# A change to a kernel

A Trainium2 kernel in raw Bass. Each change is traced through the code before it is run; then its result is given, and at the end why.

## The inputs

From the reference program:

~~~python
D_MODEL = 1024
BATCH = 1
SEQ = 512
DEPTH = 2
GRID_W = 64
CTX_LEN = 256
HEAD_DIM = 64
N_Q_HEADS = 8
N_KV_HEADS = 2
Q_GROUP = N_Q_HEADS // N_KV_HEADS
ATTN_W = N_Q_HEADS * HEAD_DIM
KV_W = N_KV_HEADS * HEAD_DIM
POOL_WINDOWS = (2, 4, 8, 16)
N_POOL_GROUPS = len(POOL_WINDOWS)
POOL_W = D_MODEL // 2
POOL_GROUP_W = POOL_W // N_POOL_GROUPS
CONV_W = D_MODEL // 2
CONV_K = 31
N_BRANCHES = 3
Q_END = ATTN_W
K_END = Q_END + KV_W
V_END = K_END + KV_W
P_END = V_END + POOL_W
C_END = P_END + 2 * CONV_W
IN_W = C_END + N_BRANCHES * D_MODEL
D_FF = -(-8 * D_MODEL // (3 * 256)) * 256
Q_BLOCK = 128
ROPE_THETA = 10000.0
EPS = 1e-6
kernel_name = 'hybrid_gqa_pool_conformer_prefix_dit'
_drawn_inputs = setup_inputs
def setup_inputs(seed: int = 0) -> dict:
    key = jax.random.key(seed)
    ks = jax.random.split(key, 32)
    f32 = jnp.float32
    D = D_MODEL
    def nrm(k, shape, scale):
        return jax.random.normal(k, shape, f32) * scale
    return {
        'x': nrm(ks[0], (BATCH, SEQ, D), 1.0),
        'c': nrm(ks[1], (BATCH, D), 1.0),
        'ctx': nrm(ks[2], (BATCH, CTX_LEN, D), 1.0),
        'c_ctx': nrm(ks[3], (D,), 1.0),
        'w_ada': nrm(ks[4], (DEPTH, D, 6 * D), 0.5 * D ** -0.5),
        'b_ada': nrm(ks[5], (DEPTH, 6 * D), 0.01),
        'g_pre1': 1.0 + nrm(ks[6], (DEPTH, D), 0.05),
        'g_post1': 1.0 + nrm(ks[7], (DEPTH, D), 0.05),
        'g_pre2': 1.0 + nrm(ks[8], (DEPTH, D), 0.05),
        'g_post2': 1.0 + nrm(ks[9], (DEPTH, D), 0.05),
        'w_in': nrm(ks[10], (DEPTH, D, IN_W), D ** -0.5),
        'q_norm': 1.0 + nrm(ks[11], (DEPTH, HEAD_DIM), 0.05),
        'k_norm': 1.0 + nrm(ks[12], (DEPTH, HEAD_DIM), 0.05),
        'w_attn_o': nrm(ks[13], (DEPTH, ATTN_W, D), ATTN_W ** -0.5),
        'pool_w': nrm(ks[14], (DEPTH, N_POOL_GROUPS, POOL_GROUP_W, POOL_GROUP_W), POOL_GROUP_W ** -0.5),
        'pool_scale': 1.0 + nrm(ks[15], (DEPTH, POOL_W), 0.05),
        'w_pool_o': nrm(ks[16], (DEPTH, POOL_W, D), POOL_W ** -0.5),
        'conv_dw': nrm(ks[17], (DEPTH, CONV_K, CONV_W), CONV_K ** -0.5),
        'conv_b': nrm(ks[18], (DEPTH, CONV_W), 0.01),
        'conv_ln_g': 1.0 + nrm(ks[19], (DEPTH, CONV_W), 0.05),
        'conv_ln_b': nrm(ks[20], (DEPTH, CONV_W), 0.01),
        'w_conv_o': nrm(ks[21], (DEPTH, CONV_W, D), CONV_W ** -0.5),
        'w_out': nrm(ks[22], (DEPTH, D, D), D ** -0.5),
        'w_ffn_in': nrm(ks[23], (DEPTH, D, 2 * D_FF), D ** -0.5),
        'w_ffn_out': nrm(ks[24], (DEPTH, D_FF, D), D_FF ** -0.5),
    }
def setup_inputs(seed=0):
    import zlib
    import numpy as np
    out = dict(_drawn_inputs(seed))
    spreads = {}
    factors = {'ctx': 4.27,
     'b_ada': 2.752,
     'g_post1': 2.727,
     'g_post2': 2.798,
     'q_norm': 8.0,
     'k_norm': 8.0,
     'pool_scale': 3.311,
     'conv_b': 8.0,
     'conv_ln_g': 4.166,
     'conv_ln_b': 28.013}
    for name, (base, spread) in spreads.items():
        noise = np.random.default_rng([zlib.crc32(name.encode()), seed]).standard_normal(out[name].shape)
        drawn = base * np.exp(spread * noise) if base else spread * noise
        out[name] = __import__('jax').numpy.asarray(drawn.astype(out[name].dtype))
    for name, factor in factors.items():
        out[name] = (out[name] * factor).astype(out[name].dtype)
    return out
~~~

## The kernel

This version passes the check below. Parts that the changes do not touch are left out, as marked.

~~~python
from contextlib import ExitStack, contextmanager
import numpy as np
import concourse.bass as bass
from concourse import mybir
F32 = mybir.dt.float32
F32R = mybir.dt.float32r
ACT = mybir.ActivationFunctionType
ALU = mybir.AluOpType
AX = mybir.AxisListType
P = 128
D = 1024
KT = D // P
CTX, LAT = 256, 512
T = CTX + LAT
LAYERS = 2
# ... lines 16 to 19 left out
BR = 4
TAPS = 31
# ... lines 22 to 26 left out
RING = 4
RAW = 2
ADA = 48
S_K, S_V, S_Q, S_CONV, S_P0, S_POOL, S_P1, S_P2, S_OUT, S_FF = 0, 2, 4, 8, 16, 32, 40, 56, 72, 80
FF_IN, FF_OUT = [], []
_s = S_FF
for _n in GROUPS:
    FF_IN.append(_s)
    FF_OUT.append(_s + 2 * _n)
# ... lines 36 to 44 stand in the diff
V_LG, V_LB = V_CB + BR, V_CB + 2 * BR
NV = V_LB + BR
C_ID, C_ONE, C_BLK, C_ROT, C_EDGE, C_COS, C_SIN = 0, 128, 256, 384, 512, 576, 576 + T
NC = C_SIN + T
GC, GL = HALF, HALF + CTX + HALF
# ... lines 50 to 62 left out
def build(nc, io, known):
    noted, strides = {}, {}
    old_marks, old_strides = known
    class Tally:
        def __init__(self, name):
            self.name, self.sem, self.n = name, ctx.enter_context(nc.semaphore(name)), 0
            self.start, self.key, self.i = None, None, None
            tallies[name] = self
        def up(self, *name):
            self.n += 1
            if name:
                assert name not in noted, name
                noted[name] = (self.name, self.n, self.key)
            return self.sem, 1
        def ago(self, back=0):
            v = self.n - back
            if self.key is None:
                return self.sem, max(v, 1)
            return self.sem, self.i * old_strides.get((self.key, self.name), 0) + max(v, 1)
    tallies = {}
    def seen(*name, i=None, back=0):
        if name not in old_marks:
            assert not old_marks, name
            return tallies["rounded"].sem, 1
        tally, value, key = old_marks[name]
        if key is None or i is None:
            assert key is None or back == 0, name
            return tallies[tally].sem, value
        stride = old_strides[(key, tally)]
        return tallies[tally].sem, i * stride + (value - back * stride)
# ... lines 93 to 108 left out
    with ctx:
        def sb(name, shape, dt=F32):
            return ctx.enter_context(nc.sbuf_tensor(name, [P] + shape, dt))
# ... lines 112 to 119 left out
        x, pt0h, pt0l, cg, cacc, ct, ml = overlay(
            "region_x", 4 * BR * (GW + CW) + 32,
            [("x", [KT, T], F32)],
            [("pt0h", [6, LAT], F32R), ("pt0l", [6, LAT], F32R)],
            [("conv_in", [BR, GW], F32), ("conv_acc", [BR, CW], F32)],
            [("conv_norm", [BR, T], F32)],
# ... lines 126 to 147 left out
        ada_raw = sb("ada_raw", [2, KT * P])
        t1, t2, t3 = (sb(n, [800]) for n in ("t1", "t2", "t3"))
# ... lines 150 to 155 stand in the diff
        ps = ctx.enter_context(nc.psum_tensor("ps", [P, 8, 512], F32))
        psf = ps[:].rearrange("p b n -> p (b n)")
        A = [psf[:, 0:1024], psf[:, 1024:2048]]
# ... lines 159 to 164 stand in the diff
        def sem(name):
# ... lines 166 to 175 stand in the diff
        act_out = Tally("act_out")
        dve_tmp = Tally("dve_tmp")
# ... lines 178 to 184 left out
        def at(w, c0, c1):
            return w[:, 256 + c0:256 + c1]
        def units(ly):
            out, b = [], 0
            for h in range(HEADS):
                for q0, nq, nk in ([(CTX, 4, T)] + ([(0, 2, CTX)] if ly == 0 else [])):
# ... lines 191 to 202 stand in the diff
                src = io["w"][s] if i is None else io["w"][bass.ds(i * RING + s, 1)].rearrange(
# ... lines 204 to 216 stand in the diff
                    pat = [slab_blocks((s + k) % SLABS) for k in range(RING)]
                    n = 0
# ... lines 219 to 221 left out
                    if n >= 2 and s >= RAW:
                        with sp.Fori(0, n) as i:
                            for k in range(RING):
                                load(s + k, pat[k], i)
                        s += RING * n
# ... lines 227 to 238 stand in the diff
            with pool.Fori(0, LAYERS * SLABS // RING) as i:
                for k in range(RING):
                    pool.wait_ge(rounded.sem, i * RING + (k + 1))
                    nc.gpsimd.tensor_tensor(wl[:, k, :], raw[:, k % RAW, :], wh[:, k, :],
                                            ALU.subtract).then_inc(split, 1)
        @block.tensor
# ... lines 245 to 251 stand in the diff
                last_use[w] = name
            def gemm(out, slabs, xh, xl, cols, i=None, k_ready=None, start_k=0, n_k=None):
                kt = 0
                n_k = sum(nb for _, nb in slabs)
                for s, nb in slabs:
                    pe.wait_ge(split, s + 1 if i is None else i * RING + (s + 1))
                    for b in range(nb):
                        if k_ready is not None:
                            pe.wait_ge(*k_ready(kt))
                        for n, (w, m) in enumerate(((wh, xh), (wh, xl), (wl, xh))):
                            for c0, c1, _ in cols:
                                ins = nc.tensor.matmul(
                                    at(out, c0, c1), w[:, s % RING, b * P:(b + 1) * P], m[:, kt, c0:c1],
# ... lines 265 to 285 stand in the diff
            def n_cols(k):
# ... lines 287 to 294 stand in the diff
                cols, full = chunks(lo), chunks(0)
# ... lines 296 to 303 stand in the diff
                    if n == "v":
                        take("B", "vt", ly)
                        pe.wait_ge(*seen("vcopy", ly))
                        for k in range(6):
                            ins = nc.tensor.transpose(at(B, k * P, (k + 1) * P), t1[:, k * P:(k + 1) * P], ident)
# ... lines 309 to 315 stand in the diff
                    if name in "kv":
                        s = s0 + (S_K if name == "k" else S_V)
                        gemm(A[w], [(s, 4), (s + 1, 4)], hh, hl, full,
# ... lines 319 to 328 stand in the diff
                us = units(ly)
                def scores(u):
                    h, q0, nk, q, nq, b = us[u]
                    take(u % 2, "scores", ly, u)
                    if u == 0:
                        pe.wait_ge(*seen("tile", ly, "k"))
                    if q == 0:
                        pe.wait_ge(*seen("tile", ly, f"q{h // 2}"))
                    ks = [(0, CTX), (CTX, T)] if nk == T else [(0, CTX)]
                    for part in range(2):
                        for c0, c1 in ks:
                            ins = nc.tensor.matmul(
                                at(A[u % 2], c0, c1), qs[:, h, q0 + q * P:q0 + (q + 1) * P],
                                kk[:, 2 * (h // 4) + part, c0:c1], start=(part == 0), stop=(part == 1))
                    ins.then_inc(*pe_done.up("scores", ly, u))
                def transposes(u):
                    h, q0, nk, q, nq, b = us[u]
                    take("B", "pt", ly, u)
                    pe.wait_ge(*seen("normed", ly, u))
# ... lines 348 to 373 stand in the diff
                    gemm(A[0], [(s, 8)], hh, hl, cols)
                    take(1, "cval", ly, j)
# ... lines 376 to 384 left out
                def branch_loop(b, xh, xl, ready):
                    for w in range(2):
                        take(w, "gate" if w == 0 else "value", ly, b, 1)
                    pe.wait_ge(*ready)
                    with repeat(pe, KT // 2, ly, "branch", b) as i:
# ... lines 390 to 396 stand in the diff
                del last_use[0], last_use[1]
                for n, (kind, g) in enumerate(POOL_ORDER):
# ... lines 399 to 402 left out
                    else:
                        take(1, "pout", ly, g)
                        gemm(A[1], [(s, 1)], dh[:].rearrange("p (a t) -> p a t", a=1),
                             dl[:].rearrange("p (a t) -> p a t", a=1), cols,
                             k_ready=lambda k: seen("dl", ly, g))
# ... lines 408 to 417 left out
                del last_use[0], last_use[1]
# ... lines 419 to 430 stand in the diff
                for g, nf in enumerate(GROUPS):
# ... lines 432 to 444 left out
                    for j in range(KT):
                        take(j % 2, "ffo", ly, g, j)
                        gemm(A[j % 2], [(s + j, nf)], midh, midl, cols,
                             k_ready=(lambda k: seen("midl", ly, g, k % 2, i=k // 2)) if j == 0 else None)
# ... lines 449 to 456 stand in the diff
            nxt = [0]
            total = LAYERS * SLABS
            def round_slab(s, i=None):
                nb = slab_blocks(s % SLABS) if s >= RING else 8
                if i is None:
                    act.wait_ge(w_loaded[s % RAW], 16 * (s // RAW + 1))
                    if s >= RING:
                        act.wait_ge(used, s - RING + 1)
# ... lines 465 to 479 left out
            def sq_in(st, lo, x_ready):
                for k in range(KT):
                    act.wait_ge(*x_ready(k))
                    if k >= 2:
                        act.wait_ge(*seen("sqadd", *st, k - 2))
                    nc.scalar.activation(ns[:, 4 + k % 2, lo:T], x[:, k, lo:T],
                                         ACT.Square).then_inc(*act_tmp.up("sq", *st, k))
            def root(buf, *name):
                act.wait_ge(*seen("var", *name))
                nc.scalar.activation(buf, buf, ACT.Sqrt).then_inc(*act_tmp.up("rs", *name))
# ... lines 490 to 496 left out
            act.dma_start(cvec[:], io["c"]).then_inc(const_loaded, 16)
# ... lines 498 to 504 stand in the diff
                s0 = ly * SLABS
# ... lines 506 to 512 stand in the diff
                prev = None
                for n, name in enumerate(["k", "v", "q0", "q1", "q2", "q3"]):
                    w, l0 = A[n % 2], (0 if name in "kv" else lo)
# ... lines 516 to 518 left out
                    if name == "v":
                        nc.scalar.activation(t1[:, 0:T], at(w, 0, T), ACT.Copy).then_inc(
# ... lines 521 to 546 left out
                us = units(ly)
                act.wait_ge(*seen("tile", ly, "q3"))
                if ly:
                    act.wait_ge(x_stored, 16 * KT)
                def o_out(b, h, q0, nq):
                    act.wait_ge(*seen("pv", ly, b))
# ... lines 553 to 558 stand in the diff
                        act.wait_ge(*seen("negmax", ly, u))
                        if u >= 2:
                            act.wait_ge(*seen("pt", ly, u - 2))
                        nc.scalar.activation(pr[:, u % 2, 0:nk], at(A[u % 2], 0, nk), ACT.Exp,
                                             bias=ust[:, 1, u % 8:u % 8 + 1], scale=HD ** -0.5,
                                             accum_out=ust[:, 2, u % 8:u % 8 + 1]).then_inc(
                            *act_out.up("free", "scores", ly, u))
                    if 1 <= u <= len(us):
                        h, q0, nk, q, nq, b = us[u - 1]
                        act.wait_ge(*seen("pt", ly, u - 1))
                        if q == 0 and b >= 2:
                            act.wait_ge(*seen("pv", ly, b - 2))
                        ph = (pt0h, pt1h)[b % 2]
# ... lines 572 to 580 stand in the diff
                        *act_hi.up("oh", ly, j))
                for j in range(BR):
# ... lines 583 to 585 left out
                    nc.scalar.activation(t1[:, lo:T], at(A[0], lo, T), ACT.Tanh, scale=0.5).then_inc(
                        *act_out.up("free", "cgate", ly, j))
# ... lines 588 to 595 stand in the diff
                            act.wait_ge(*seen("free", "value", ly, b, c, i=i, back=1))
                            tt = (t1, t3)[c]
                            nc.scalar.activation(tt[:, lo:T], at(A[0], lo, T), ACT.Tanh, scale=0.5).then_inc(
                                *act_out.up("free", "gate", ly, b, c))
                            round_slab(s + 2 * c + 1 + RING - 1, i)
                            if b == 2:
                                act.wait_ge(*seen("macc", ly, c, i=i))
                                nc.scalar.activation(mh[:, bass.ds(i * 2 + c, 1), lo:T].rearrange("p a t -> p (a t)"),
                                                     acc[:, bass.ds(i * 2 + c, 1), lo:T].rearrange("p a t -> p (a t)"),
                                                     ACT.Copy).then_inc(*act_hi.up("mh", ly, c))
# ... lines 606 to 611 stand in the diff
                        act.wait_ge(*(seen("dev", ly, g - 1) if g else seen("pads", ly)))
                        for c0, c1, s in cols:
# ... lines 614 to 675 left out
                def y_out(j, w, scale, st):
                    if j >= 2:
                        act.wait_ge(*seen("yadd", ly, st, j - 2))
                    nc.scalar.activation((t1, t2)[j % 2][:, lo:T], at(w, lo, T), ACT.Square,
                                         scale=scale).then_inc(*act_tmp.up("ysq", ly, st, j))
                    nc.scalar.activation(acc[:, j, lo:T], at(w, lo, T), ACT.Copy, scale=scale).then_inc(
                        *act_out.up("free", "out", ly, j))
                for j in range(KT):
                    result_of(s0 + S_OUT + j)
                    if j == 0:
# ... lines 686 to 692 stand in the diff
                h_high(ly, "pre2", lo, 3 * KT)
                for g, nf in enumerate(GROUPS):
                    s = s0 + FF_IN[g]
                    with repeat(act, nf // 2, ly, "ffin", g) as i:
                        for c in range(2):
# ... lines 698 to 700 left out
                            nc.scalar.activation(t1[:, lo:T], at(A[0], lo, T), ACT.Tanh, scale=0.5).then_inc(
# ... lines 702 to 730 left out
        def _(dve):
            eng_name[id(dve)] = "dve"
            v = nc.vector
            def link(ins, tally, *name):
                ins.then_inc(*tally.up(*name))
                dve.wait_ge(*tally.ago())
# ... lines 737 to 773 left out
            def residual(ly, st, lo, which):
                dve.wait_ge(*seen("rs", ly, st))
                for k in range(KT):
                    for c0, c1, s in chunks(lo):
                        ins = v.scalar_tensor_tensor(
# ... lines 779 to 781 left out
                        ins.then_inc(*dve_tmp.up())
                    dve.wait_ge(*dve_tmp.ago())
# ... lines 784 to 795 stand in the diff
                    return
                which, col = {1: (0, V_GPRE1), 2: (1, V_GPOST1), 4: (2, V_GPRE2), 5: (3, V_GPOST2)}[g]
                for s in range(2):
                    gv = vec[:, ly, col:col + KT]
                    if g in (1, 4):
                        ins = v.scalar_tensor_tensor(out=gain[:, ly, which, :, s], in0=m[:, :, s], scalar=1.0,
                                                     in1=gv, op0=ALU.add, op1=ALU.mult)
                    else:
# ... lines 804 to 810 stand in the diff
                                        in1=cvec[:].rearrange("p a b -> p (a b)"), op0=ALU.add, op1=ALU.mult),
                 dve_tmp)
# ... lines 813 to 818 left out
            for ly in range(LAYERS):
                s0 = ly * SLABS
# ... lines 821 to 828 stand in the diff
                        dve.wait_ge(*seen("vh", ly))
                        v.tensor_tensor(vl[:].rearrange("p a b -> p (a b)"), at(B, 0, T),
                                        vh[:].rearrange("p a b -> p (a b)"), ALU.subtract).then_inc(
# ... lines 832 to 844 stand in the diff
                    link(v.tensor_tensor(t2[:, l0:T], t2[:, l0:T], t3[:, l0:T], ALU.add), dve_tmp)
# ... lines 846 to 849 left out
                    for a in range(2):
                        if name == "k":
                            for p in range(2):
                                ins = v.tensor_tensor(kk[64 * p:64 * p + 64, 2 * a + 1, :], t2[64 * a:64 * a + 64, 0:T],
                                                      kk[64 * a:64 * a + 64, 2 * a, :], ALU.subtract)
                                ins.then_inc(*(dve_lo.up("tile", ly, name) if a and p else dve_lo.up()))
                        else:
                            j = int(name[1])
                            ins = v.tensor_tensor(qs[64 - 64 * a:128 - 64 * a, 2 * j + a, l0:T],
# ... lines 859 to 885 left out
                for j in range(BR):
                    dve.wait_ge(*seen("oh", ly, j))
                    v.tensor_tensor(ol[:, j, lo:T], o_raw[:, j, lo:T], oh[:, j, lo:T], ALU.subtract).then_inc(
                        *dve_lo.up("ol", ly, j))
                a0 = 0 if lo == 0 else GL - HALF
                for p0, p1 in ([(0, GC)] if lo == 0 else []) + [(GL - HALF, GL), (GL + LAT, GW)]:
                    v.memset(cg[:, :, p0:p1], 0.0).then_inc(*dve_tmp.up())
                dve.wait_ge(*dve_tmp.ago())
                def tap(j, t, shift):
                    w = vec[:, ly, bass.ds(V_DW + j * TAPS + t, 1)]
# ... lines 896 to 902 stand in the diff
                    for c0, c1, s in cols:
                        g0 = GC if s else GL
                        ins = v.scalar_tensor_tensor(out=cg[:, j, g0:g0 + c1 - c0], in0=t1[:, c0:c1], scalar=1.0,
# ... lines 906 to 912 left out
                def merge(b, c, i):
# ... lines 914 to 928 left out
                    if b == 2:
                        dve.wait_ge(*seen("mh", ly, c, i=i))
                        f = bass.ds(i * 2 + c, 1)
                        v.tensor_tensor(ml[:, f, lo:T].rearrange("p a t -> p (a t)"), dst,
                                        mh[:, f, lo:T].rearrange("p a t -> p (a t)"), ALU.subtract).then_inc(
                            *dve_lo.up("ml", ly, c))
# ... lines 935 to 948 stand in the diff
                b0 = 0 if lo == 0 else UL - 8
                for n, (kind, g) in enumerate(POOL_ORDER):
                    if kind == "w":
                        dve.wait_ge(*seen("yph", ly, g))
                        v.scalar_tensor_tensor(out=ypl[:, g, lo:T], in0=at(A[1], lo, T),
                                               scalar=vec[:, ly, V_PS + g:V_PS + g + 1], in1=yph[:, g, lo:T],
                                               op0=ALU.mult, op1=ALU.subtract).then_inc(
# ... lines 956 to 1016 left out
                for j in range(KT):
# ... lines 1018 to 1024 left out
                    elif j == 5:
                        variance(ca[1], lo, BR * P, ly, "conv", stat=("cvar", ly))
                        ln_scale()
# ... lines 1028 to 1033 stand in the diff
                def y_add(st, j):
                    dve.wait_ge(*seen("ysq", ly, st, j))
                    ins = (v.tensor_copy(t3[:, lo:T], t1[:, lo:T]) if j == 0 else
                           v.tensor_tensor(t3[:, lo:T], t3[:, lo:T], (t1, t2)[j % 2][:, lo:T], ALU.add))
                    link(ins, dve_tmp, "yadd", ly, st, j)
                    if j == KT - 1:
# ... lines 1040 to 1054 stand in the diff
                        for c in range(2):
                            f = bass.ds(i * 2 + c, 1)
# ... lines 1057 to 1060 left out
                            dve.wait_ge(used, i * RING + (s + 2 * c + 2))
# ... lines 1062 to 1069 left out
                    for j in range(KT):
                        if g:
                            dve.wait_ge(used, s0 + FF_OUT[g] + j + 1)
                            link(v.tensor_tensor(acc[:, j, lo:T], acc[:, j, lo:T], at(A[j % 2], lo, T), ALU.add),
# ... lines 1074 to 1084 stand in the diff
    known = build(scratch[0], scratch[1], ({}, {}))
    build(nc, io, known)
# ... lines 1087 to 1090 left out
    def put(s, w, cols, k0=0, k1=KT):
# ... lines 1092 to 1145 left out
def kernel(**inputs):
# ... lines 1147 to 1154 left out
    vec = np.zeros((P, LAYERS, NV), np.float32)
    ada = np.empty((LAYERS, ADA, P, KT * P), np.float32)
# ... lines 1157 to 1163 stand in the diff
            m = fv(a[k][l])
            vec[:, l, col:col + m.shape[1]] = m
        for col, k in ((V_QN, "q_norm"), (V_KN, "k_norm")):
# ... lines 1167 to 1175 stand in the diff
        nc = Bacc("TRN2", target_bir_lowering=False, num_devices=1, dynamic_dma_scratch_size=1024)
        io = {k: nc.dram_tensor(f"in_{k}", v.shape, F32, kind="ExternalInput").ap() for k, v in arrays.items()}
        io["xs"] = nc.dram_tensor("x_between", (P, KT, T), F32).ap()
        io["out"] = nc.dram_tensor("out", (P, KT, LAT), F32, kind="ExternalOutput").ap()
        return nc, io
    nc, io = core()
# ... lines 1182 to 1185 left out
~~~

## The check

Each version is built for the chip and then run in the instruction-level simulator with its race detector on. The run must end, and the outputs must be finite and agree with the reference within bounds. A version can fail by a data race, a semaphore race, a deadlock, NaN or inf, wrong values, a read of memory that it has not written, or a refusal by the build. The simulator fills memory that was never written with NaN and refuses most reads of bytes that still belong to an earlier tile. The race detector takes semaphore waits and drains, with what follows from them, as order. Queue order serves between TensorE's matmuls and transposes, except in the row-tile case below; on another engine it does not order a compute instruction's write after an earlier compute instruction's read, whatever the distance. It also counts as data races, when nothing orders them, two engines on one PSUM bank and 32-partition quadrant, reads included; two matmuls from different row tiles of one tiling mode into one bank and quadrant; and two Pool instructions in which different Q7 cores both read or both write the same 16 partitions, the cores being counted from each operand's start partition. A wait on an engine's compute instruction covers its earlier compute instructions. Most reads of SBUF or PSUM bytes last written under another tensor's name are refused, padding included.

## Change 1, to the kernel above

~~~diff
--- before.py
+++ after.py
@@ -36,9 +36,13 @@
     _s += 2 * _n + KT
 SLABS = _s
 POOL_ORDER = (("u", 0), ("u", 1), ("w", 0), ("u", 2), ("w", 1), ("u", 3), ("w", 2), ("w", 3))
-ADA_PLAN = [(0, 0, 0), (0, 1, 0), (0, 2, S_Q + 1), (0, 3, S_Q + 2), (0, 4, S_Q + 3), (0, 5, S_Q + 4),
-            (1, 0, S_FF), (1, 1, S_FF), (1, 2, SLABS), (1, 3, SLABS), (1, 4, SLABS + S_Q + 1),
-            (1, 5, SLABS + S_FF)]
+ADA_PE = 2 * KT
+ADA_STEPS = {}
+for _ly, _phase, _first, _width in ((0, "p1", S_P1, 2), (0, "out", S_OUT, 1), (0, "ffo0", FF_OUT[0], 1),
+                                    (0, "ffo1", FF_OUT[1], 1), (1, "p1", SLABS + S_P1, 2)):
+    for _j in range(KT):
+        ADA_STEPS[(_ly, _phase, _j)] = (ADA_PE + 2 * len(ADA_STEPS), _first + _width * _j)
+assert ADA_PE + 2 * len(ADA_STEPS) == LAYERS * ADA
 V_BADA, V_GPRE1, V_GPOST1, V_GPRE2, V_GPOST2 = 0, 48, 56, 64, 72
 V_QN, V_KN, V_PS, V_DW = 80, 81, 82, 86
 V_CB = V_DW + BR * TAPS
@@ -150,6 +154,7 @@
         const = sb("const", [NC])
         vec = sb("vec", [LAYERS, NV])
         cvec, silu_c = sb("cvec", [KT, 2]), sb("silu_c", [KT, 2])
+        c_row = sb("c_row", [2, D])
         mod = sb("mod", [LAYERS, ADA, 2])
         gain = sb("gain", [LAYERS, 4, KT, 2])
         ust = sb("unit_stats", [4, 8])
@@ -159,6 +164,7 @@
         B = psf[:, 2048:3072]
         O = psf[:, 3072:3584]
         DD = psf[:, 3584:4096]
+        OD = psf[:, 3072:4096]
         ident, ones = const[:, C_ID:C_ID + P], const[:, C_ONE:C_ONE + P]
         blk, rot = const[:, C_BLK:C_BLK + P], const[:, C_ROT:C_ROT + P]
         cos, sin = const[:, C_COS:C_COS + T], const[:, C_SIN:C_SIN + T]
@@ -166,10 +172,12 @@
             return ctx.enter_context(nc.semaphore(name))
         w_loaded = [sem(f"w_loaded{k}") for k in range(RAW)]
         ada_loaded = [sem(f"ada_loaded{k}") for k in range(2)]
-        const_loaded, x_loaded, x_stored, out_stored = (
-            sem(n) for n in ("const_loaded", "x_loaded", "x_stored", "out_stored"))
+        const_loaded, c_row_loaded, x_stored, out_stored = (
+            sem(n) for n in ("const_loaded", "c_row_loaded", "x_stored", "out_stored"))
+        x_loaded = [sem(f"x_loaded{k}") for k in range(KT)]
         rounded, split, used = Tally("rounded"), sem("split"), sem("used")
-        ada_used = Tally("ada_used")
+        ada_sum = Tally("ada_sum")
+        ada_dot = Tally("ada_dot")
         pe_done = Tally("pe_done")
         act_tmp = Tally("act_tmp")
         act_hi = Tally("act_hi")
@@ -191,12 +199,20 @@
                     out += [(h, q0, nk, q, nq, b) for q in range(nq)]
                     b += 1
             return out
+        def value_steps(us):
+            todo, out = [], {}
+            for u in range(2, len(us) + 2):
+                if us[u - 2][3] == us[u - 2][4] - 1:
+                    parts = 1 if us[u - 2][2] == CTX else 3
+                    todo += [(u - 2, part, parts) for part in range(parts)]
+                n = 1 if u < len(us) + 1 else len(todo)
+                out[u], todo = todo[:n], todo[n:]
+            return out
         block = ctx.enter_context(nc.Block())
         @block.sync
         def _(sp):
             eng_name[id(sp)] = "sp"
             total = LAYERS * SLABS
-            ada_n = [0]
             def load(s, blocks, i=None):
                 if s >= RAW or i is not None:
                     sp.wait_ge(split, s - RAW + 1 if i is None else i * RING + (s - RAW + 1))
@@ -204,13 +220,10 @@
                     "a p n -> (a p) n")
                 sp.dma_start(raw[:, s % RAW, 0:blocks * P], src[:, 0:blocks * P]).then_inc(
                     w_loaded[s % RAW], 16)
-            def load_ada(ly, g):
-                for n in range(8 * g, 8 * g + 8):
-                    k = ada_n[0]
-                    if k >= 2:
-                        sp.wait_ge(*seen("ada", k - 2))
-                    sp.dma_start(ada_raw[:, k % 2, :], io["ada"][ly, n]).then_inc(ada_loaded[k % 2], 16)
-                    ada_n[0] += 1
+            def load_ada(k):
+                if k >= 2:
+                    sp.wait_ge(*seen("ada", k - 2))
+                sp.dma_start(ada_raw[:, k % 2, :], io["ada"][k // ADA, k % ADA]).then_inc(ada_loaded[k % 2], 16)
             def load_run(a, b):
                 s = a
                 while s < b:
@@ -227,12 +240,17 @@
                     else:
                         load(s, pat[0])
                         s += 1
+            for k in range(ADA_PE):
+                load_ada(k)
             at_s = 0
-            for ly, g, before in ADA_PLAN:
-                stop = 0 if before == 0 else min(before + RING - 1, total)
+            for k, slab in ADA_STEPS.values():
+                stop = min(slab + RING + 1, total)
                 load_run(at_s, stop)
                 at_s = stop
-                load_ada(ly, g)
+                if k == ADA_PE:
+                    sp.dma_start(c_row[:], io["c_row"]).then_inc(c_row_loaded, 16)
+                load_ada(k)
+                load_ada(k + 1)
             load_run(at_s, total)
         @block.gpsimd
         def _(pool):
@@ -245,7 +263,6 @@
         def _(pe):
             eng_name[id(pe)] = "pe"
             last_use = {}
-            ada_n = [0]
             def take(w, *name):
                 if w in last_use:
                     pe.wait_ge(*seen("free", *last_use[w]))
@@ -265,21 +282,20 @@
                                     start=(kt == 0 and n == 0), stop=(kt == n_k - 1 and n == 2))
                         kt += 1
                     ins.then_inc(used, 1)
-            def ada(ly, g):
-                take("D", "ada", ly, g)
-                for t in range(8):
-                    k = ada_n[0]
+            def ada(g):
+                take("D", "ada", 0, g)
+                for k in range(KT * g, KT * (g + 1)):
                     pe.wait_ge(ada_loaded[k % 2], 16 * (k // 2 + 1))
+                    t = k % KT
                     for b in range(KT):
                         ins = nc.tensor.matmul(DD[:, 2 * t:2 * t + 2], ada_raw[:, k % 2, b * P:(b + 1) * P],
                                                silu_c[:, b, :], start=(b == 0), stop=(b == KT - 1))
-                    ins.then_inc(*ada_used.up("ada", k))
-                    ada_n[0] += 1
-            def sums(mat, src, cols, need, *name):
-                take("B", *name)
+                    ins.then_inc(*ada_sum.up("ada", k))
+            def sums(mat, src, cols, need, *name, w="B"):
+                take(w, *name)
                 pe.wait_ge(*seen(*need))
                 for c0, c1, _ in cols:
-                    ins = nc.tensor.matmul(at(B, c0, c1), mat, src(c0, c1), start=True, stop=True)
+                    ins = nc.tensor.matmul(at(B if w == "B" else OD, c0, c1), mat, src(c0, c1), start=True, stop=True)
                 ins.then_inc(*pe_done.up(*name))
             def t_cols(t):
                 return lambda c0, c1: t[:, c0:c1]
@@ -287,8 +303,10 @@
                 return lambda c0, c1: ns[:, k, c0:c1]
             pe.wait_ge(const_loaded, 16 * 3)
             pe.wait_ge(*seen("silu"))
-            ada(0, 0)
-            ada(0, 1)
+            ada(0)
+            ada(1)
+            take("D", "end")
+            del last_use["D"]
             for ly in range(LAYERS):
                 s0 = ly * SLABS
                 lo = lo_of(ly)
@@ -296,8 +314,6 @@
                 def pre_ready(k):
                     return seen("hl", ly, "pre1", k)
                 sums(ones, n_cols(6), full, ("sqadd", ly, "pre1", KT - 1), "stat", ly, "pre1")
-                if ly == 1:
-                    ada(1, 3)
                 tiles = ["k", "v", "q0", "q1", "q2", "q3"]
                 def finish(n):
                     c = full if n in "kv" else cols
@@ -309,7 +325,7 @@
                         ins.then_inc(*pe_done.up("vt", ly))
                     else:
                         sums(blk, t_cols(t1), c, ("tsq", ly, n), "stat", ly, n)
-                        sums(rot, t_cols(t2), c, ("free", "gemm", ly, n), "rot", ly, n)
+                        sums(rot, t_cols(t2), c, ("free", "gemm", ly, n), "rot", ly, n, w="OD")
                 for n, name in enumerate(tiles):
                     w = n % 2
                     take(w, "gemm", ly, name)
@@ -319,10 +335,6 @@
                              k_ready=pre_ready if name == "k" else None)
                     else:
                         gemm(A[w], [(s0 + S_Q + n - 2, 8)], hh, hl, cols)
-                        if ly == 0:
-                            ada(0, n)
-                        elif n == 2:
-                            ada(1, 4)
                     if n:
                         finish(tiles[n - 1])
                 finish(tiles[-1])
@@ -348,26 +360,34 @@
                     for k in range(nk // P):
                         ins = nc.tensor.transpose(at(B, k * P, (k + 1) * P), pr[:, u % 2, k * P:(k + 1) * P], ident)
                     ins.then_inc(*pe_done.up("pt", ly, u))
-                def values(u):
+                def values(u, part, parts):
                     h, q0, nk, q, nq, b = us[u]
-                    take("O", "pv", ly, b)
-                    if u < 6:
-                        pe.wait_ge(*seen("tile", ly, "v"))
-                    pe.wait_ge(*seen("free", "pt", ly, u))
+                    if b == 0 and part == 0:
+                        take("OD", "pvs", ly)
+                        del last_use["OD"]
+                    if part == 0:
+                        take("O", "pv", ly, b)
+                        if b == 0:
+                            pe.wait_ge(*seen("tile", ly, "v"))
+                        pe.wait_ge(*seen("free", "pt", ly, u))
                     ph, pl = ((pt0h, pt0l), (pt1h, pt1l))[b % 2]
                     d0 = HD * (h // 4)
-                    for k in range(nk // P):
+                    share = nk // P // parts
+                    for k in range(part * share, (part + 1) * share):
                         for n, (v, p) in enumerate(((vh, ph), (vh, pl), (vl, ph))):
                             ins = nc.tensor.matmul(O[0:HD, 0:nq * P], v[:, k, d0:d0 + HD], p[:, k, 0:nq * P],
                                                    start=(k == 0 and n == 0), stop=(k == nk // P - 1 and n == 2))
-                    ins.then_inc(*pe_done.up("pv", ly, b))
+                    if part == parts - 1:
+                        ins.then_inc(*pe_done.up("pv", ly, b))
+                scores(0)
+                plan = value_steps(us)
                 for u in range(len(us) + 2):
-                    if u < len(us):
-                        scores(u)
+                    if u + 1 < len(us):
+                        scores(u + 1)
                     if 1 <= u <= len(us):
                         transposes(u - 1)
-                    if u >= 2 and us[u - 2][3] == us[u - 2][4] - 1:
-                        values(u - 2)
+                    for step in plan.get(u, ()):
+                        values(*step)
                 for j in range(BR):
                     s = s0 + S_CONV + 2 * j
                     take(0, "cgate", ly, j)
@@ -390,7 +410,7 @@
                         for c in range(2):
                             pe.wait_ge(*seen("free", "gate", ly, b, 1 - c, i=i, back=1 - c))
                             branch(b, xh, xl, None, i, c)
-                branch_loop(0, oh, ol, ("rounded",) if False else seen("ol", ly, BR - 1))
+                branch_loop(0, oh, ol, seen("ol", ly, BR - 1))
                 last_use[0], last_use[1] = ("gateend", ly, 0), ("valueend", ly, 0)
                 pe.wait_ge(*seen("free", "gate", ly, 0, 1, i=KT // 2 - 1))
                 pe.wait_ge(*seen("free", "value", ly, 0, 1, i=KT // 2 - 1))
@@ -419,12 +439,9 @@
                 for j in range(KT):
                     take(j % 2, "out", ly, j)
                     gemm(A[j % 2], [(s0 + S_OUT + j, 8)], mh, ml, cols,
-                         k_ready=(lambda k: seen("ml", ly, k // 2 * 0 + k % 2, i=k // 2)) if j == 0 else None)
+                         k_ready=(lambda k: seen("ml", ly, k % 2, i=k // 2)) if j == 0 else None)
                 sums(ones, t_cols(t3), cols, ("ysum", ly, "post1"), "stat", ly, "post1")
-                ada(1, 0) if ly == 0 else ada(1, 5)
                 sums(ones, n_cols(6), cols, ("sqadd", ly, "pre2", KT - 1), "stat", ly, "pre2")
-                if ly == 0:
-                    ada(1, 1)
                 for k in range(2):
                     if k in last_use:
                         pe.wait_ge(*seen("free", *last_use.pop(k)))
@@ -449,8 +466,6 @@
                     for k in range(2):
                         pe.wait_ge(*seen("free", *last_use.pop(k)))
                 sums(ones, t_cols(t3), cols, ("ysum", ly, "post2"), "stat", ly, "post2")
-                if ly == 0:
-                    ada(1, 2)
         @block.scalar
         def _(act):
             eng_name[id(act)] = "act"
@@ -498,7 +513,7 @@
             act.dma_start(vec[:], io["vec"]).then_inc(const_loaded, 16)
             act.dma_start(const[:], io["const"]).then_inc(const_loaded, 16)
             for k in range(KT):
-                act.dma_start(x[:, k, :], io["x"][:, k, :]).then_inc(x_loaded, 16)
+                act.dma_start(x[:, k, :], io["x"][:, k, :]).then_inc(x_loaded[k], 16)
             act.wait_ge(const_loaded, 16 * 3)
             nc.scalar.activation(silu_c[:], cvec[:], ACT.Tanh, scale=0.5).then_inc(*act_tmp.up("ctanh"))
             for ly in range(LAYERS):
@@ -506,7 +521,7 @@
                 lo = lo_of(ly)
                 cols, full = chunks(lo), chunks(0)
                 if ly == 0:
-                    sq_in((0, "pre1"), 0, lambda k: (x_loaded, 16 * KT))
+                    sq_in((0, "pre1"), 0, lambda k: (x_loaded[k], 16))
                 root(ns[:, 1, 0:T], ly, "pre1")
                 rounds(s0 + RING - 1)
                 h_high(ly, "pre1", 0, 0)
@@ -553,6 +568,7 @@
                     p = 64 * (h % 2)
                     nc.scalar.activation(o_raw[p:p + 64, h // 2, q0:q0 + nq * P], O[0:HD, 0:nq * P],
                                          ACT.Copy).then_inc(*act_out.up("free", "pv", ly, b))
+                plan = value_steps(us)
                 for u in range(len(us) + 3):
                     if u < len(us):
                         h, q0, nk, q, nq, b = us[u]
@@ -572,9 +588,10 @@
                         nc.scalar.activation(ph[:, 0:nk // P, q * P:(q + 1) * P],
                                              at(B, 0, nk).rearrange("p (k q) -> p k q", q=P),
                                              ACT.Copy).then_inc(*act_hi.up("pth", ly, u - 1))
-                    if u >= 3 and us[u - 3][3] == us[u - 3][4] - 1:
-                        h, q0, nk, q, nq, b = us[u - 3]
-                        o_out(b, h, q0, nq)
+                    for v, part, parts in plan.get(u - 1, ()):
+                        if part == parts - 1:
+                            h, q0, nk, q, nq, b = us[v]
+                            o_out(b, h, q0, nq)
                 act.wait_ge(*act_out.ago())
                 for j in range(BR):
                     nc.scalar.activation(oh[:, j, lo:T], o_raw[:, j, lo:T], ACT.Copy).then_inc(
@@ -588,8 +605,6 @@
                     result_of(s0 + S_CONV + 2 * j + 1)
                 def branch_loop(b):
                     s = s0 + (S_P0, S_P2)[b // 2]
-                    for c in range(2):
-                        pass
                     with repeat(act, KT // 2, ly, "branch", b) as i:
                         for c in range(2):
                             result_of(s + 2 * c, i)
@@ -606,6 +621,13 @@
                     nxt[0] += RING * (KT // 2)
                 act.wait_ge(*seen("free", "cval", ly, BR - 1))
                 branch_loop(0)
+                if ly == 0:
+                    act.wait_ge(c_row_loaded, 16)
+                    for n in range(2):
+                        if n:
+                            act.wait_ge(*seen("c_silu", n - 1))
+                        nc.scalar.activation(OD, c_row[:, n, :], ACT.Tanh, scale=0.5).then_inc(
+                            *act_tmp.up("c_tanh", n))
                 for n, (kind, g) in enumerate(POOL_ORDER):
                     result_of(s0 + S_POOL + n)
                     if kind == "u":
@@ -686,7 +708,8 @@
                         act.wait_ge(*seen("ml", ly, 1, i=KT // 2 - 1))
                     y_out(j, A[j % 2], 0.5, "post1")
                 for k in range(KT):
-                    act.dma_start(x[:, k, lo:T], (io["x"] if ly == 0 else io["xs"])[:, k, lo:T]).then_inc(x_loaded, 16)
+                    act.dma_start(x[:, k, lo:T], (io["x"] if ly == 0 else io["xs"])[:, k, lo:T]).then_inc(
+                        x_loaded[k], 16)
                 root(ns[:, 0, lo:T], ly, "post1")
                 sq_in((ly, "pre2"), lo, lambda k: seen("x", ly, "post1", k))
                 root(ns[:, 1, lo:T], ly, "pre2")
@@ -784,12 +807,14 @@
                     link(v.tensor_tensor(x[:, k, lo:T], x[:, k, lo:T], ns[:, 2 + k % 2, lo:T], ALU.add),
                          dve_tmp, "x", ly, st, k)
             def modulation(ly, g):
-                dve.wait_ge(*seen("ada", ada_k[(ly, g)]))
                 m = mod[:, ly, 8 * g:8 * g + 8, :]
-                d = DD[:, 0:16].rearrange("p (t s) -> p t s", s=2)
                 b = vec[:, ly, V_BADA + 8 * g:V_BADA + 8 * g + 8]
+                first = ly == 0 and g < 2
+                if first:
+                    dve.wait_ge(*seen("ada", 8 * g + 7))
+                src = DD[:, 0:16].rearrange("p (t s) -> p t s", s=2) if first else m
                 for s in range(2):
-                    ins = v.tensor_tensor(m[:, :, s], d[:, :, s], b, ALU.add)
+                    ins = v.tensor_tensor(m[:, :, s], src[:, :, s], b, ALU.add)
                     ins.then_inc(*(dve_out.up("free", "ada", ly, g) if s else dve_out.up()))
                 dve.wait_ge(*dve_out.ago())
                 if g in (0, 3):
@@ -804,7 +829,18 @@
                         ins = v.tensor_tensor(gain[:, ly, which, :, s], m[:, :, s], gv, ALU.mult)
                     ins.then_inc(*dve_tmp.up())
                 dve.wait_ge(*dve_tmp.ago())
-            ada_k = {(ly, g): 8 * n + 7 for n, (ly, g, _) in enumerate(ADA_PLAN)}
+            def ada_step(*step):
+                if step not in ADA_STEPS:
+                    return
+                for k in (ADA_STEPS[step][0], ADA_STEPS[step][0] + 1):
+                    dve.wait_ge(ada_loaded[k % 2], 16 * (k // 2 + 1))
+                    for s in range(2):
+                        link(v.tensor_tensor_reduce(out=OD, in0=ada_raw[:, k % 2, :], in1=c_row[:, s, :],
+                                                    scale=1.0, scalar=0.0, op0=ALU.mult, op1=ALU.add,
+                                                    accum_out=mod[:, k // ADA, k % ADA, s:s + 1]),
+                             ada_dot, *(("ada", k) if s else ()))
+                    if k % KT == KT - 1:
+                        modulation(k // ADA, k % ADA // KT)
             dve.wait_ge(*seen("ctanh"))
             link(v.scalar_tensor_tensor(out=silu_c[:].rearrange("p a b -> p (a b)"),
                                         in0=silu_c[:].rearrange("p a b -> p (a b)"), scalar=1.0,
@@ -821,8 +857,6 @@
                 lo = lo_of(ly)
                 cols, full = chunks(lo), chunks(0)
                 normalise(ly, "pre1", 0, 0, 0)
-                if ly == 1:
-                    modulation(1, 3)
                 for n, name in enumerate(["k", "v", "q0", "q1", "q2", "q3"]):
                     l0 = 0 if name in "kv" else lo
                     if name == "v":
@@ -832,13 +866,9 @@
                             *dve_lo.up("free", "vt", ly))
                         noted[("tile", ly, "v")] = noted[("free", "vt", ly)]
                         continue
-                    if ly == 0 and n >= 2:
-                        modulation(0, n)
-                    if ly == 1 and n == 2:
-                        modulation(1, 4)
                     variance(t1[:, l0:T], l0, HD, ly, name)
                     dve.wait_ge(*seen("rot", ly, name))
-                    v.tensor_tensor(t3[:, l0:T], at(B, l0, T), sin[:, l0:T], ALU.mult).then_inc(
+                    v.tensor_tensor(t3[:, l0:T], at(OD, l0, T), sin[:, l0:T], ALU.mult).then_inc(
                         *dve_out.up("free", "rot", ly, name))
                     link(v.tensor_tensor(t2[:, l0:T], t2[:, l0:T], cos[:, l0:T], ALU.mult), dve_tmp)
                     dve.wait_ge(*dve_out.ago())
@@ -896,7 +926,7 @@
                     src = cg[:, j, bass.ds(shift + a0, CW - a0)]
                     return v.scalar_tensor_tensor(out=cacc[:, j, a0:CW], in0=src, scalar=w,
                                                   in1=cacc[:, j, a0:CW], op0=ALU.mult, op1=ALU.add)
-                FIRST = TAPS - 6 * (KT // 2)
+                FIRST = TAPS - 5 * (KT // 2)
                 for j in range(BR):
                     dve.wait_ge(*seen("free", "cgate", ly, j))
                     dve.wait_ge(used, s0 + S_CONV + 2 * j + 2)
@@ -935,14 +965,20 @@
                 with repeat(dve, KT // 2, ly, "branch", 0) as i:
                     for c in range(2):
                         merge(0, c, i)
-                        for t in range(3):
+                        for t in range(3 - c):
                             for j in range(BR):
                                 dve.wait_ge(*dve_tap.ago(BR - 1))
-                                shift = i * 6 + (FIRST + 3 * c + t)
+                                shift = i * 5 + (FIRST + 3 * c + t)
                                 tap(j, shift, shift).then_inc(*dve_tap.up())
                 dve.wait_ge(*dve_tap.ago())
                 dve.wait_ge(*dve_out.ago())
                 link(v.memset(t1[:, UC + CTX:UL], 0.0), dve_tmp, "taps", ly)
+                if ly == 0:
+                    for n in range(2):
+                        dve.wait_ge(*seen("c_tanh", n))
+                        link(v.scalar_tensor_tensor(out=c_row[:, n, :], in0=OD, scalar=1.0, in1=c_row[:, n, :],
+                                                    op0=ALU.add, op1=ALU.mult), dve_tmp, "c_silu", n)
+                        link(v.tensor_scalar(c_row[:, n, :], c_row[:, n, :], 0.5, None, ALU.mult), dve_tmp)
                 if lo == 0:
                     v.memset(t1[:, 0:UC], 0.0).then_inc(*dve_tmp.up())
                 link(v.memset(t1[:, UL + LAT:UW], 0.0), dve_tmp, "pads", ly)
@@ -1028,6 +1064,7 @@
                     elif j >= 6:
                         ln_silu(2 * (j - 6))
                         ln_silu(2 * (j - 6) + 1)
+                    ada_step(ly, "p1", j)
                 with repeat(dve, KT // 2, ly, "branch", 2) as i:
                     for c in range(2):
                         merge(2, c, i)
@@ -1040,15 +1077,14 @@
                         noted[("ysum", ly, st)] = noted[("yadd", ly, st, j)]
                 for j in range(KT):
                     y_add("post1", j)
+                    ada_step(ly, "out", j)
                 variance(ns[:, 0, lo:T], lo, D, ly, "post1")
-                dve.wait_ge(x_loaded, 16 * KT * (ly + 2))
+                for k in range(KT):
+                    dve.wait_ge(x_loaded[k], 16 * (ly + 2))
                 residual(ly, "post1", lo, 1)
                 sq_add((ly, "pre2"), lo)
-                modulation(1, 0 if ly == 0 else 5)
                 variance(ns[:, 1, lo:T], lo, D, ly, "pre2")
                 normalise(ly, "pre2", lo, 2, 3 * KT)
-                if ly == 0:
-                    modulation(1, 1)
                 for g, nf in enumerate(GROUPS):
                     s = s0 + FF_IN[g]
                     with repeat(dve, nf // 2, ly, "ffin", g) as i:
@@ -1074,11 +1110,12 @@
                                  dve_out, "free", "ffo", ly, g, j)
                         if g == 2:
                             y_add("post2", j)
+                        else:
+                            ada_step(ly, f"ffo{g}", j)
                 variance(ns[:, 0, lo:T], lo, D, ly, "post2")
                 residual(ly, "post2", lo, 3)
                 if ly == 0:
                     sq_add((1, "pre1"), 0)
-                    modulation(1, 2)
                     variance(ns[:, 1, 0:T], 0, D, 1, "pre1")
     return noted, strides
 def program(nc, scratch, io):
@@ -1157,7 +1194,7 @@
     for l in range(LAYERS):
         slabs_of(l, *(a[k][l] for k in ("w_in", "w_attn_o", "pool_w", "w_pool_o", "w_conv_o", "w_out",
                                         "w_ffn_in", "w_ffn_out")), w[l * SLABS:(l + 1) * SLABS])
-        ada[l] = a["w_ada"][l].reshape(KT, P, ADA, P).transpose(2, 1, 0, 3).reshape(ADA, P, KT * P)
+        ada[l] = a["w_ada"][l].T.reshape(ADA, P, D)
         vec[:, l, V_BADA:V_BADA + ADA] = fv(a["b_ada"][l])
         for col, k in ((V_GPRE1, "g_pre1"), (V_GPOST1, "g_post1"), (V_GPRE2, "g_pre2"), (V_GPOST2, "g_post2"),
                        (V_PS, "pool_scale"), (V_CB, "conv_b"), (V_LG, "conv_ln_g"), (V_LB, "conv_ln_b")):
@@ -1167,9 +1204,11 @@
             for h in range(P // HD):
                 vec[h * HD:(h + 1) * HD, l, col] = a[k][l]
         vec[:, l, V_DW:V_DW + BR * TAPS] = a["conv_dw"][l].T.reshape(BR, P, TAPS).transpose(1, 0, 2).reshape(P, -1)
+    ada[0, :ADA_PE] = a["w_ada"][0].reshape(KT, P, ADA, P).transpose(2, 1, 0, 3).reshape(ADA, P, KT * P)[:ADA_PE]
     arrays = {
         "x": np.ascontiguousarray(fm(np.concatenate([a["ctx"][0], a["x"][0]], 0))),
         "c": np.ascontiguousarray(fm(np.stack([a["c"][0], a["c_ctx"]], 0))),
+        "c_row": np.ascontiguousarray(np.broadcast_to(np.stack([a["c"][0], a["c_ctx"]], 0), (P, 2, D))),
         "w": w, "ada": ada, "vec": vec, "const": constants(),
     }
     def core():
~~~

### Trace

1. Hunks in order.
- `ADA_PLAN` becomes `ADA_PE` = 16 plus `ADA_STEPS`, each step carrying two `ada` columns and one slab number.
- `c_row` [2, D] in SBUF and `OD` (PSUM columns 3072 to 4096, banks 6 and 7) are new.
- `x_loaded` is split per k; `c_row_loaded`, `ada_sum` and `ada_dot` are new.
- `value_steps` is new and splits the pv matmuls into parts.
- SP: `load_ada(k)`; slab loads run to `slab + RING + 1`; `c_row` is loaded at `k == ADA_PE`.
- PE: `ada(g)` runs twice only; "rot" sums go to `OD`; `values` comes in parts; `scores` is one unit ahead.
- ACT: per-k `x_loaded`; `o_out` follows the plan; two Tanh of `c_row` into `OD` after `branch_loop(0)`.
- DVE: `modulation` reads `mod` in place; `ada_step` uses `tensor_tensor_reduce`; tap counts go from 3+3 to 3+2; `c_row` silu; `x_loaded[k]` waits.
- Host: `ada` rows are transposed and `c_row` is broadcast.

2. Is the step table complete? There are 5 phases of 8 steps, hence 40 entries with k from 16 to 94 in twos, and 16 + 80 = 96 = 2·48. Phase "p1" of layer 0 gives k 16..31 (groups 2 and 3), "out" gives 4 and 5, "ffo0" gives layer 1 groups 0 and 1, "ffo1" gives 2 and 3, and layer 1 "p1" gives 4 and 5. Group 2 precedes `residual(ly, "post1", ...)`, and layer 1 group 0 precedes the `pre1` normalise. The `k % KT == KT - 1` test fires after the eighth column of each group. The table holds.

3. Is the tap count still 31? `FIRST = TAPS - 5 * 4` = 11. In the loop c=0 does offsets 0,1,2 and c=1 does 3,4, so i=0 covers 11..15 and i=3 covers 26..30. Every tap is met once.

4. "rot" in `OD`: `at(OD, c0, c1)` shifts by 256, so the context chunk lies in bank 6 and the 512 latent columns fill bank 7. Each matmul stays in one bank. `take("D", "end")` waits for the last modulation read before the first rot. For attention, `take("OD", "pvs", ly)` waits for the last rot read before O is written. In layer 1 the first rot is behind `("sqadd", 1, "pre1", KT - 1)`, which lies on DVE after all earlier `ada_step` writes of `OD`. No unordered access appears.

5. Operands of the dot: in0 and in1 are SBUF starting at partition 0, and the output is fp32 PSUM written by VectorE. The Trainium skill allows VectorE to write 4-byte dtypes to PSUM. `accum_out` goes to one `mod` column. Each is linked through `ada_dot` before the next, and `modulation` reads after that wait. `c_row` adds 8 KiB per partition; the whole space total cannot be formed from the printed lines.

6. Who writes `c_row`, and when? SP runs `for k, slab in ADA_STEPS.values()`. First item: k = 16, slab = `S_P1` = 40. `stop = min(40 + 4 + 1, total)` = 45. Then `load_run(0, 45)` runs, and only afterwards `if k == ADA_PE: sp.dma_start(c_row[:], io["c_row"])`. So the `c_row` DMA is issued after the load of slab 44. That load executes `sp.wait_ge(split, s - RAW + 1)`, which is `split >= 43`. A Fori form gives the same value through `i * RING + (s - RAW + 1)`.

7. Who brings `split` to 43? GpSimd increments it once per slab after `pool.wait_ge(rounded.sem, i * RING + (k + 1))`, so slab 42 must have been rounded. Rounding is done by ACT's `round_slab`, which has `act.wait_ge(used, s - RING + 1)`, i.e. `used >= 39`: slab 38 must have been consumed by TensorE.

8. Where is ACT when it needs `c_row`? After `branch_loop(0)` with ly = 0 it executes `act.wait_ge(c_row_loaded, 16)`. The loop covers slabs 16 to 31 and rounds `s + 2 * c + 1 + RING - 1` with i: for i = 3, c = 1 that is 16 + 2 + 1 + 3 + 12 = 34. Rounding of slab 42 belongs to the pool and later phases, whose `result_of(s0 + S_POOL + n)` calls follow the wait in program order.

9. Could `used` reach 39 before that wait by another path, since the bodies of `result_of` and `rounds` are left out? Slab 38 is `S_POOL + 6`, in the pool phase. The third pool item is ("w", 0), slab 34, whose `gemm` has `k_ready=lambda k: seen("dl", ly, g)`. ACT's pool work starts with `act.wait_ge(*(seen("dev", ly, g - 1) if g else seen("pads", ly)))`, and that loop is after the `c_row` wait. DVE emits "pads" only after `dve.wait_ge(*seen("c_tanh", n))`, and "c_tanh" is incremented by ACT after `act.wait_ge(c_row_loaded, 16)`. So TensorE cannot get past the pool phase, and `used` stays below 39, whatever the hidden helper does.

10. The chain by hand: SP waits for `split` 43; GpSimd waits for `rounded` 43; ACT waits for `c_row_loaded` 16, with slabs to about 34 rounded; `c_row_loaded` waits for SP to pass slab 44. waits for "c_tanh" 0 and TensorE for ACT's pool work. Does any other line load `c_row` or raise `c_row_loaded`? Only the SP line shown raises it. Would the DMA be issued early because queues differ? It is on the same `sp` program, and an engine's wait stops its sequencer before later instructions. The cycle is closed with no escape.

11. Remaining places. `load_ada(16)` waits on `seen("ada", 14)`, from PE's `ada(1)`, and comes after the `c_row` load anyway. `value_steps` drains its list at the last u through `n = len(todo)`, and ACT uses `plan.get(u - 1)`; every part 0 of a unit is behind `("free", "pt", ly, u)` by the wait in `values`. Per-k `x_loaded` counts are 16 for the first load, 32 after layer 0 and 48 after layer 1, matching `16 * (ly + 2)`. The dot over 1024 columns matches `a["w_ada"][l].T.reshape(ADA, P, D)`; columns below 16 of layer 0 keep the old layout.

12. Weighing: the values and bank orders that the printed lines decide hold. The SP order against ACT's new wait makes a circular wait on every schedule: `c_row` arrives after slab 44, and slab 44 needs rounding that ACT does only after `c_row`. The run is expected to stop in layer 0, just after the first branch loop. A space refusal in the build from the 8 KiB of `c_row` is the lesser alternative.

Verdict before the run: it deadlocks (chance of passing: 4 in 100).

### Result

The version deadlocked.

~~~text
DeadlockException: Deadlock detected!
simulate(): machine quiescent with 10 timeline(s) still parked — deadlock:
  Core 0: SP waits for PL, PL waits for ACT, ACT waits for SP.
  The program has branches, so an instruction said to be still to come may never run.
  Core 0: SP is stuck at I-185 (DMACopy, kernel.py:221): split (Sem117) is 35 and must be >= 36. PL I-945 (TensorTensor, kernel.py:260) adds 1 on each pass of its loop, and PL is stuck in that loop at I-957; 3 more instructions would add to it.
  Core 0: PL is stuck at I-957 (TensorTensor, kernel.py:260): rounded (Sem116) is 35 and must be >= 36. ACT I-9577 (Activation, kernel.py:483) would add 1, but comes 3 instructions after I-9572, where ACT is stuck; 160 more instructions would add to it.
  Core 0: ACT is stuck at I-9572 (Activation, kernel.py:629): c_row_loaded (Sem105) is 0 and must be >= 16. SP I-200 (DMACopy, kernel.py:251) would add 16, but comes 8 instructions after I-185, where SP is stuck.
  Core 0: DVE is stuck at I-12584 (TensorScalarPtr, kernel.py:979): act_tmp (Sem122) is 20 and must be >= 21. ACT I-9572 (Activation, kernel.py:629) would add 1, but ACT is stuck at it; 120 more instructions w
~~~

## Trying a fix

Step 10 found this cycle: ACT waits for `c_row_loaded` 16, which I-200 would add, behind SP's slab loads. SP stops earlier than predicted, at slab 37 (`split` 35, needs 36); PL lacks `rounded` 36. The `c_row` DMA must precede every slab load.

~~~diff
--- before.py
+++ after.py
@@ -243,4 +243,5 @@
             for k in range(ADA_PE):
                 load_ada(k)
+            sp.dma_start(c_row[:], io["c_row"]).then_inc(c_row_loaded, 16)
             at_s = 0
             for k, slab in ADA_STEPS.values():
@@ -248,6 +249,4 @@
                 load_run(at_s, stop)
                 at_s = stop
-                if k == ADA_PE:
-                    sp.dma_start(c_row[:], io["c_row"]).then_inc(c_row_loaded, 16)
                 load_ada(k)
                 load_ada(k + 1)
~~~

`c_row` has its own SBUF tensor and this one load, so it can arrive before slab 0; ACT's wait then needs no rounding. Likely no second cycle appears with the later `ada` loads. Space is unchanged. The remaining risk is code not yet reached: the `tensor_tensor_reduce` into `OD`, in-place `modulation` and left-out uses of banks 6 and 7. Chance of passing: 80 in 100.

The patched version passed the check.

The run confirms the move: the patched version passed, though it was not run on a chip. The patch cures the fault and gives up no part of the change. The cause's "must precede every slab load" is too strong: ahead of slab 37's load is enough, as earlier ones wait only for `split` counts up to 35. The pass also covers the dots and the in-place `modulation` that the deadlock hid. That no second cycle follows is shown by the run, not by the printed lines: the body of `result_of` is left out.

## Why change 1 failed

A DMA standing behind a wait in its engine's program cannot satisfy what that wait depends on. This follows from the code; the Trainium skill's DMA page adds that semaphore waits are held on the issuing sequencer before dispatch, so a chip would hang too (not run). Before the change `c_row` and ACT's wait for it did not exist; ACT's printed waits for SP's loads were those of `round_slab`, each on the slab it rounds.

The trace in hindsight. Steps 6 to 10 decided it, by the right cause.

Step 10 is false in its state: "SP waits for `split` 43; GpSimd waits for `rounded` 43". Both wait for 36; 43 is what slab 44 would need, and SP stops seven loads earlier, at slab 37. Step 8's last rounded slab, 34, agrees with the reported 35.

Step 9 argued round the left-out `result_of` and `rounds` through printed lines (where `dl` is raised is left out), and the message confirms the cycle. The doubt in steps 5 and 12 about space is settled: the failing version was built and simulated, and the patched version passed with the same tensors.

To carry over. When a DMA is placed behind waits in one engine's program, check that each of those waits can be met before the DMA's consumer proceeds.
